# A change to a kernel

A Trainium2 kernel in raw Bass. Each change is traced through the code before it is run; then its result is given, and at the end why.

## The inputs

From the reference program:

~~~python
D_MODEL = 1024
BATCH = 1
SEQ = 128
DEPTH = 2
DEC_BATCH = 1
DEC_SEQ = 512
PAST_LEN = 128
GRID_W = 64
NORM_EPS = 1e-6
D_FF = 4 * D_MODEL
N_EVEN = (DEPTH + 1) // 2
N_ODD = DEPTH // 2
HEAD_DIM = 64
A_HEADS = 8
A_KV_HEADS = 2
A_WIDTH = A_HEADS * HEAD_DIM
A_KV_WIDTH = A_KV_HEADS * HEAD_DIM
Q_BLOCK = 128
ROPE_THETA = 10000.0
ATTN_SCALE = HEAD_DIM ** -0.5
B_HEADS = 8
B_DK = 64
B_DV = 64
B_FDIM = B_HEADS * B_DK
B_VDIM = B_HEADS * B_DV
B_CHUNK = 64
AB_SIZES = (A_WIDTH, A_KV_WIDTH, A_KV_WIDTH, B_FDIM, B_FDIM, B_FDIM, B_VDIM, B_VDIM)
AB_IN = A_WIDTH + 2 * A_KV_WIDTH + 3 * B_FDIM + 2 * B_VDIM
AB_OUT = A_WIDTH + B_VDIM
C_N = 64
C_HEADS = D_MODEL // C_N
DECAY_LORA = 64
AAA_LORA = 64
GATE_LORA = 128
LN_X_EPS = 64e-5
kernel_name = 'hybrid_dit_gqa_hgrn2_rwkv7_step'
~~~

The reference program's inputs, by name, type and shape:

~~~text
x_prompt: float32 [1, 128, 1024]
x_sample: float32 [1, 512, 1024]
cache_attn_k: float32 [1, 1, 128, 2, 64]
cache_attn_v: float32 [1, 1, 128, 2, 64]
state_hgrn_fwd: float32 [1, 1, 8, 64, 64]
state_hgrn_bwd: float32 [1, 1, 8, 64, 64]
state_rwkv_fwd: float32 [1, 1, 16, 64, 64]
state_rwkv_bwd: float32 [1, 1, 16, 64, 64]
c: float32 [1, 1024]
c_ctx: float32 [1024]
ada_w: float32 [2, 1024, 6144]
ada_b: float32 [2, 6144]
norm1_w: float32 [2, 1024]
norm2_w: float32 [2, 1024]
ab_w_in: float32 [1, 1024, 3328]
ab_w_out: float32 [1, 1024, 1024]
attn_q_norm: float32 [1, 64]
attn_k_norm: float32 [1, 64]
hgrn_lb: float32 [2, 512]
hgrn_g_norm: float32 [1, 64]
rwkv_mix: float32 [1, 6, 1024]
rwkv_wr: float32 [1, 1024, 1024]
rwkv_wk: float32 [1, 1024, 1024]
rwkv_wv: float32 [1, 1024, 1024]
rwkv_wo: float32 [1, 1024, 1024]
rwkv_w0: float32 [1, 2, 1024]
rwkv_w1: float32 [1, 2, 1024, 64]
rwkv_w2: float32 [1, 2, 64, 1024]
rwkv_a0: float32 [1, 2, 1024]
rwkv_a1: float32 [1, 2, 1024, 64]
rwkv_a2: float32 [1, 2, 64, 1024]
rwkv_g1: float32 [1, 1024, 128]
rwkv_g2: float32 [1, 128, 1024]
rwkv_k_k: float32 [1, 1024]
rwkv_k_a: float32 [1, 1024]
rwkv_r_k: float32 [1, 16, 64]
rwkv_ln_w: float32 [1, 1024]
rwkv_ln_b: float32 [1, 1024]
mlp_w1: float32 [2, 1024, 4096]
mlp_w2: float32 [2, 4096, 1024]
~~~

## The kernel

This version passes the check below. Parts that the changes do not touch are left out, as marked.

~~~python
from contextlib import ExitStack
import numpy as np
import concourse.bass as bass
from concourse import mybir
F32 = mybir.dt.float32
F32R = mybir.dt.float32r
ALU = mybir.AluOpType
ACT = mybir.ActivationFunctionType
AXX = mybir.AxisListType.X
P = 128
D = 1024
KT = D // P
NS, NP_ = 512, 128
T = NS + NP_
# ... lines 15 to 63 left out
U_X, U_H = 0, 8
# ... lines 65 to 67 left out
U_R, U_RK, U_RV, U_MID, U_XI = 16, 24, 32, 40, 43
RING = 65 * T
SLOT = 4096
ARENA = RING + 2 * SLOT
# ... lines 72 to 84 left out
def program(nc, a, o):
    with ExitStack() as ctx:
# ... lines 87 to 103 left out
        def S(name):
            if name not in sems:
                sems[name] = ctx.enter_context(nc.semaphore(name))
            return sems[name]
        def unit(u, n=1):
            return AR[:, u * T:(u + n) * T] if n == 1 else AR[:, u * T:(u + n) * T].rearrange("p (u t) -> p u t", u=n)
        def flat(off, n):
            return AR[:, off:off + n]
# ... lines 112 to 136 left out
        V, A, G = nc.vector, nc.scalar, nc.gpsimd
# ... lines 138 to 195 left out
        def load_blocks(sp, name, after=lambda i: None, skip=0):
            for i, (w, kt, n, _) in enumerate(stages[name]):
                if i < skip:
                    continue
                b = first_block[name] + i
                if b >= ADA_FIRST:
                    sp.wait_ge(S("tile_product"), tiles_upto[b - 3 if b < ADA_FIRST + 2 else b - 1])
                dst = slot(b, kt, n)
                if w in ("lora_w1", "lora_a1"):
                    src = a["rwkv_w1" if w == "lora_w1" else "rwkv_a1"][0]
                    parts = [(dst[:, :, 64 * d:64 * d + 64], src[d].rearrange("(k p) n -> p k n", p=P)) for d in range(2)]
                else:
                    parts = [(dst, w)]
                for x, y in parts:
                    sp.dma_start(x, y).then_inc(loaded(b), 16)
                after(i)
# ... lines 212 to 221 left out
        def products(pe, name, act, each=None, after=lambda n: None):
            n = first_tile[name]
            for i, (_, kt, cn, tiles) in enumerate(stages[name]):
# ... lines 225 to 227 left out
                for kind, j, _x in tiles:
                    pb = 2 * (n % 2)
                    if n - first_tile[name] >= 2:
                        pe.wait_ge(S("tile_evacuated"), n - 1)
# ... lines 232 to 253 left out
                    last.then_inc(S("tile_product"), 1)
# ... lines 255 to 321 left out
                act.wait_ge(S("tile_product"), fast_n[f - 2][0] + 1)
# ... lines 323 to 348 left out
            last.then_inc(S("tile_product"), 1)
# ... lines 350 to 356 left out
            act.wait_ge(S("tile_product"), (first_tile["ada1"] + LATE.index((l, b)) if late(l, b) else first_tile["ada0"] + b) + 1)
# ... lines 358 to 373 left out
        def ada_dve(dve, step, l, b0, b1):
# ... lines 375 to 386 left out
            V.memset(SML[:, 20:21], 0.0).then_inc(S("tile_evacuated"), b1 - b0)
        norms = [0]
        NORM_AT = [(24, 25, 26), (U_S, U_S + 1, U_S + 5), (16, 17, 18), (U_S, U_S + 1, U_S + 5)]
        def norm_square(act, i, k, ready, count, first_half=None):
# ... lines 391 to 394 left out
            if first_half:
                c0, after = first_half
                A.activation(to[:, c0:T], x[:, c0:T], ACT.Square)
                act.wait_ge(S(ready), after)
# ... lines 399 to 523 left out
        def mlp_sp(sp, l):
            for n, (grp, kind, b) in enumerate(BLOCKS):
                g = NBLK * l + n
                if n >= 2:
# ... lines 528 to 530 left out
                    else:
                        sp.wait_ge(S("slot_low"), 28 * group_n(l, before) + max(x for x, (d, _j) in enumerate(PREPARED) if d == i) + 1)
# ... lines 533 to 639 left out
        def weight_sums(dve, l, grp, i, part):
            g, n = NBLK * l + 8 * grp + 4 + i, 3 * (4 * group_n(l, grp) + i)
            w = quarters(g)
            if n:
                dve.wait_ge(S("slot_low"), 28 * group_n(l, grp - (i == 0)) + SUMS_DONE[i - 1][part])
# ... lines 645 to 648 left out
            else:
                dve.wait_ge(S("weight_sums"), n + part)
                V.tensor_tensor(SUMS[:, 1 + part], SUMS[:, part], w[:, (0, 2)[part - 1]], ALU.add).then_inc(S("weight_sums"), 1)
# ... lines 652 to 666 left out
        def mlp_act(act, step, l):
# ... lines 668 to 679 left out
            def sums_high(grp, b, part):
                act.wait_ge(S("hidden_sums"), 2 * (4 * group_n(l, grp) + b) + part + 1)
# ... lines 682 to 712 left out
        def mlp_dve(dve, step, l):
# ... lines 714 to 716 left out
            def hidden(grp, b):
# ... lines 718 to 729 left out
                for part in range(2):
                    dve.wait_ge(S("hidden_high"), 4 * n + 3 + part)
                    o = slice(4 + 2 * part, 6 + 2 * part)
                    V.tensor_tensor(HBL[:, b, o, :], h[:, o, :], HBH[:, b, 3 + 2 * part:5 + 2 * part, :], ALU.subtract).then_inc(S("hidden_split"), 1)
# ... lines 734 to 807 left out
        def in_dve(dve, step):
# ... lines 809 to 813 left out
            f0 = fast_first["in"]
            fast_low(dve, f0)
            dve.wait_ge(S("in_split"), KT)
            dve.wait_ge(S("tile_product"), fast_n[f0][0])
# ... lines 818 to 821 left out
            for n in range(n0 + 11, n0 + 31):
# ... lines 823 to 829 left out
                if U_F <= x < U_F + 8:
                    dve.wait_ge(S("tile_evacuated"), n + 1)
                    p = (x - U_F) % 4
                    V.tensor_scalar(unit(x), unit(x), LB[:, 5, p:p + 1], LB[:, 4, p:p + 1], ALU.mult, ALU.add)
                elif i >= 23:
                    dve.wait_ge(S("gate_sigmoid"), i - 22)
                    V.tensor_tensor(in_halves(unit(x)), halves(2 * (n % 2)), in_halves(unit(U_S + n % 2)), ALU.mult).then_inc(S("tile_evacuated"), 1)
        def out_x(name, k):
            return unit((U_MIX if name == "out0" else U_R) + k)
        def residual_dve(dve, name, gate):
            ADA = ADAS[:, int(name[-1]), :, :]
            X = unit(U_X, 8)
            f0 = fast_first[name]
# ... lines 843 to 847 left out
            for n, _, (_, j, m) in tile_list(name):
                dve.wait_ge(S("tile_product"), n + 1)
# ... lines 850 to 853 left out
                ins.then_inc(S("tile_evacuated"), 1)
# ... lines 855 to 859 left out
        def out_splits_act(act, step, name):
            f0 = fast_first[name]
# ... lines 862 to 866 left out
            for k in range(KT):
                if k < 6:
                    fast_high(act, f0 + 2 + k)
                norm_square(act, i, k, "tile_evacuated", first_tile[name] + k + 1)
# ... lines 871 to 873 left out
        def evac_act(act, name, func, tm_dst, after=lambda n: None, gated=lambda x: False):
            first_gated = first_tile["in"] + 23
            for n, i, (kind, j, x) in tile_list(name):
                act.wait_ge(S("tile_product"), n + 1)
                pb = 2 * (n % 2)
                if gated(x) and kind == "cm":
                    if n - first_gated >= 2:
                        act.wait_ge(S("tile_evacuated"), n - 1)
# ... lines 882 to 887 left out
                elif kind == "cm":
# ... lines 889 to 892 left out
                ins.then_inc(S("tile_evacuated"), 1)
                if n + 2 in fast_of and fast_raw(fast_of[n + 2])[0] == name:
                    fast_high(act, fast_of[n + 2])
                after(n)
        VA = unit(U_VA).rearrange("p (t c) -> p t c", t=TT_)
        COS = flat((U_S + 4) * T, NS)
        SIN = flat((U_S + 4) * T + NS, NS)
        KD = flat((U_S + 4) * T + 2 * NS, 2 * 768).rearrange("p (k t) -> p k t", k=2)
        ROPED = flat((U_S + 4) * T + 2 * NS + 2 * 768, NS)
        CK = flat((U_S + 9) * T, 256).rearrange("p (a c) -> p a c", a=2)
        KOUT = flat((U_S + 9) * T + 256, 128)
# ... lines 904 to 906 left out
        def qk_act(act, step, n):
            i = n - first_tile["in"]
            if 10 <= i < 15:
                k = i - 10
                act.wait_ge(S("tile_evacuated"), n + 1)
# ... lines 912 to 924 left out
            if i == 17:
# ... lines 926 to 929 left out
                for kv in range(2):
                    r0 = 64 * kv
                    for half in range(2):
                        h = slice(64 * half, 64 * half + 64)
# ... lines 934 to 969 left out
        def qk_loads(sp):
            sp.wait_ge(S("norm_out"), KT)
            sp.dma_start(flat((U_S + 4) * T, 2 * NS), a["rope"]).then_inc(S("rope_loaded"), 16)
# ... lines 973 to 976 left out
        HALF = [slice(0, 64), slice(64, 128)]
# ... lines 978 to 981 left out
        def attn_pe(pe):
            def scores(m):
# ... lines 984 to 986 left out
                for c0, n, b in ((0, NS, 0), (NS, NP_, 1)) if t < 4 else ((T, NP_, 0),):
                    for h, r in enumerate(HALF):
# ... lines 989 to 999 left out
            def values(m):
# ... lines 1001 to 1005 left out
                vc = slice(64 * (hp // 2), 64 * (hp // 2) + 64)
                for j in range(kt):
                    v = VA[:, 4, vc] if t == 4 else (VA[:, j, vc] if j < 4 else CK[:, 1, vc])
                    for h, r in enumerate(HALF):
# ... lines 1010 to 1087 left out
        h0 = U_H * T
        HGM = flat(h0, 1024).rearrange("p (s d h c) -> p s d h c", s=2, d=2, h=2)
        HKT = flat(h0 + 1024, 512).rearrange("p (s d c) -> p s d c", s=2, d=2)
        HS = flat(h0 + 1536, 2 * 2 * 11 * 64).rearrange("p (s d x v) -> p s d x v", s=2, d=2, x=11)
        HS2 = flat(h0 + 1536 + 2816, 128).rearrange("p (d v) -> p d v", d=2)
        HDEC = flat(h0 + 1536 + 2944, 40).rearrange("p (s d c) -> p s d c", s=2, d=2)
# ... lines 1094 to 1101 left out
        def hgrn_pe(pe):
            def scores(m):
# ... lines 1104 to 1107 left out
                for d in range(2):
                    t = tile_of(i, d)
                    for h in range(2):
                        r = slice(64 * h, 64 * h + 64)
# ... lines 1112 to 1123 left out
            def increments(m):
# ... lines 1125 to 1130 left out
                for d in range(2):
                    t = tile_of(i, d)
                    for x in range(2):
                        c = x if d == 0 else 1 - x
                        cr = slice(64 * c, 64 * c + 64)
                        for h in range(2):
                            r = slice(64 * h, 64 * h + 64)
# ... lines 1138 to 1140 left out
            def outputs(m):
# ... lines 1142 to 1147 left out
                for d in range(2):
                    t = tile_of(i, d)
                    for h, r in enumerate(HALF):
                        mm(PS[r, 3, 128 * d:128 * d + 128], VB[:, t, 128 * p + 64 * h:128 * p + 64 * h + 64],
                           HGM[:, m % 2, d, h, :], start=d == 0, stop=False, shared=True)
                for d in range(2):
                    t = tile_of(i, d)
                    for x in range(2):
                        c = x if d == 0 else 1 - x
                        for h, r in enumerate(HALF):
# ... lines 1158 to 1170 left out
            for m in range(NH_):
# ... lines 1172 to 1180 left out
                elif m + 1 < NH_:
# ... lines 1182 to 1345 left out
        def hgrn_sp(sp):
            def load(p):
                if p >= 2:
                    sp.wait_ge(S("hgrn_out_psum"), 5 * (p - 1))
                for d, n in enumerate(("state_hgrn_fwd", "state_hgrn_bwd")):
# ... lines 1351 to 1358 left out
                    load(p + 2)
            load(0)
            load(1)
# ... lines 1362 to 1368 stand in the diff
                    span[0] += n
                    return span[0] - n
            raise AssertionError("the arena is full")
        def take(n):
            return flat(take_at(n), n)
        XI = [unit(U_XI, 8), unit(U_XI + 8, 8)]
        def blocks4(w=1):
            return take(256 * w).rearrange("p (d w h x) -> p d w h x", d=2, w=w, h=2)
        NSLOT = NCH + 2
        ard_at, bkd_at = take_at(2 * NSLOT * 128), take_at(2 * NSLOT * 128)
        ARD = [flat(ard_at + NSLOT * 128 * d, NSLOT * 128).rearrange("p (c x) -> p c x", c=NSLOT) for d in range(2)]
        BKD = [flat(bkd_at + NSLOT * 128 * d, NSLOT * 128).rearrange("p (c x) -> p c x", c=NSLOT) for d in range(2)]
        st_at = take_at(2 * 11 * 64)
        ST = [flat(st_at + 704 * d, 704).rearrange("p (c v) -> p c v", c=11) for d in range(2)]
        UV = [take(512).rearrange("p (s j v) -> p s j v", s=2, j=4) for _ in range(2)]
        XV = [take(256).rearrange("p (s h v) -> p s h v", s=2, h=2) for _ in range(2)]
        XS = take(128).rearrange("p (d v) -> p d v", d=2)
# ... lines 1386 to 1400 stand in the diff
        P1, P3, IQ, IQ8, NT, Y1, Y2 = (blocks4() for _ in range(7))
        KB = [take(1024).rearrange("p (h d w x) -> p h d w x", h=2, d=2, w=2) for _ in range(2)]
        BTs = [take(512).rearrange("p (h d w x) -> p h d w x", h=2, d=2, w=2) for _ in range(2)]
        R, K = unit(U_R, 8), unit(U_RK, 8)
        RV = unit(U_RV, 8).rearrange("p u t -> p (u t)").rearrange("p (t c) -> p t c", t=TT_)
        MID = unit(U_MID, 3)
        SQ2, RT2 = YS, YS
        MIXES = [(1, 0, 1), (4, 1, 2), (5, 2, 3), (3, 3, 5), (0, 5, 7), (2, 7, 9)]
        def stage_of_block(i):
            return next(s for s, (_, b0, b1) in enumerate(MIXES) if b0 <= i < b1)
        def proj_tiles_upto(s):
            return first_tile["proj"] + sum(len(b[3]) for b in stages["proj"][:MIXES[s][2]])
        def scale_act(act, s, k):
            mrow = MIXES[s][0]
            if k == 0:
                act.wait_ge(S("mix_weights"), 1)
                if s >= 2:
                    act.wait_ge(S("tile_product"), proj_tiles_upto(s - 2))
            act.wait_ge(S("norm_out"), 2 * KT + k + 1)
            A.activation(XI[s % 2][:, k, :], unit(U_H, 8)[:, k, :], ACT.Identity, scale=OMM[:, 8 * mrow + k:8 * mrow + k + 1])\
                .then_inc(S("mix_scaled"), 1)
        def proj_act(act, n):
            for s in range(4):
                if n + 1 == proj_tiles_upto(s):
                    for k in range(KT):
                        scale_act(act, s + 2, k)
        def mix_dve(dve, step, s, k):
            H, xi, c = unit(U_H, 8), XI[s % 2], R_MIX + 8 * MIXES[s][0] + k
            dve.wait_ge(S("mix_scaled"), KT * s + k + 1)
            for g, (t0, n) in enumerate(GROUPS):
# ... lines 1431 to 1433 left out
            ins.then_inc(S("mixed_input"), 1)
        def mix_split(dve, step, s, k):
            x, r = XI[s % 2][:, k, :], s - 4
            dve.wait_ge(S("mixed_input"), KT * s + k + 1)
# ... lines 1438 to 1444 stand in the diff
            f0 = fast_first["proj"]
            for k in range(KT):
                mix_dve(dve, step, 4, k)
                mix_split(dve, step, 4, k)
            fast_low(dve, f0)
            fast_low(dve, f0 + 1)
            for k in range(KT):
                mix_dve(dve, step, 5, k)
                mix_split(dve, step, 5, k)
                if k < 6:
# ... lines 1455 to 1460 stand in the diff
        B_PR = {k: i + 1 for i, k in enumerate(("KB", "D", "N", "XV", "Y1", "BT", "Y2", "Y3"))}
        A_VE = {k: i + 1 for i, k in enumerate(("QD", "QO", "IQ8", "P3"))}
        A_SC = {k: i + 1 for i, k in enumerate(("Q2", "Q4"))}
        A_PO = {k: i + 1 for i, k in enumerate(("P1", "IQ2", "IQ4"))}
        B_VE = {k: i + 1 for i, k in enumerate(("KB", "Y1", "Y2", "Y3"))}
        B_SC = {k: i + 1 for i, k in enumerate(("D", "N", "XV", "BT"))}
# ... lines 1467 to 1493 left out
        ACT_ORDER = ("k_sum", ("y1", -1), "decays2", ("B1", 1), ("A1", 2), "u0", "decays4", "prompt", "bonus", ("decays1", 1), "a", ("B2", 1),
                     "state", "w", ("A2", 2), ("k_square", 1), ("BT", 1), ("decays0", 1), "u1", ("decays3", 1), ("mean", 1), ("var", 1), "final")
        POOL_ORDER = (("A2", 1), ("x1", -1), ("G", 2), ("B0", 1), "x0", ("A1", 2))
        def run_iteration(n, order, tasks, side=None, aux={}):
            for entry in order:
# ... lines 1499 to 1503 left out
                if what in ASIDE:
                    i, q = ASIDE[what]
                    if m % 5 == i and 0 <= m // 5 + q < 8:
                        side((what, m // 5 + q))
                elif what in aux:
# ... lines 1509 to 1511 left out
                elif what[0] in "xusy":
# ... lines 1513 to 1519 left out
        FIRST_ASIDE = [(x, 0) for x in ("prompt", "w", "a", "k_sum")]
        LORA = ("prompt", "w", "a")
        LAST_ASIDE = [(x, 7) for x in ("final", "mean", "var", "gate")]
        def evacuated(eng, item):
            kind, q = item
            sem, val = {"GR": ("b_vector", 4 * q + B_VE["KB"]), "BT": ("b_scalar", 4 * q + B_SC["BT"]), "final": ("rwkv_final", q + 1), "mean": ("rwkv_centred", q + 1),
                        "var": ("rwkv_y_rs", q + 1), "gate": ("rwkv_pair_done", q + 1), "prompt": ("rwkv_sig", 3 * q + 1),
                        "w": ("rwkv_sig", 3 * q + 2), "a": ("rwkv_sig", 3 * q + 3),
# ... lines 1528 to 1530 left out
        def rwkv_pe(pe):
# ... lines 1532 to 1535 left out
            def head_sums(rhs):
                for b, (t0, n) in enumerate(GROUPS):
                    for h, r in enumerate(HALF):
                        ins = mm(PS[r, 6 + b, 0:n], CON[r, C_BD64 + 64 * h:C_BD64 + 64 * h + 64], rhs[r, t0:t0 + n])
                return ins
            def lora(w, c0, t0, n):
                for d, r in enumerate(HALF):
                    for h in range(2):
                        ins = mm(PS[HALF[h], 6 + d, c0:c0 + n], LW[r, w, 64 * h:64 * h + 64], MID[r, w, t0:t0 + n])
                return ins
            def side(item):
                kind, q = item
                if before[0]:
                    evacuated(pe, before[0])
                before[0] = item
                if kind in LORA:
                    pe.wait_ge(S("rwkv_weights"), 64 * (q + 1))
                    if kind == "prompt":
                        lora(0, 0, NS, NP_)
                        lora(1, NP_, NS, NP_).then_inc(S("rwkv_lora"), 1)
                    else:
                        lora("wa".index(kind), 0, 0, NS).then_inc(S("rwkv_lora"), 1)
                elif kind == "k_sum":
                    pe.wait_ge(S("rwkv_k_square"), q + 1)
                    head_sums(SQ).then_inc(S("rwkv_k_sum"), 1)
                elif kind == "state":
                    for d in range(2):
                        for h, r in enumerate(HALF):
                            ins = mm(PS[r, 6, 64 * d:64 * d + 64], STL[r, d, :], CON[r, 64 * h:64 * h + 64])
                    ins.then_inc(S("rwkv_state_psum"), 1)
                elif kind == "final":
                    pe.wait_ge(S("rwkv_state"), 2 * (5 * q + 5))
                    for d in range(2):
                        for h, r in enumerate(HALF):
                            ins = mm(PS[r, 6, 64 * d:64 * d + 64], ST[d][r, 10, :], CON[r, 64 * h:64 * h + 64])
                    ins.then_inc(S("rwkv_final_psum"), 1)
                elif kind == "mean":
                    pe.wait_ge(S("rwkv_ysum"), q + 1)
                    head_sums(YS).then_inc(S("rwkv_mean"), 1)
                elif kind == "var":
                    pe.wait_ge(S("rwkv_yc_square"), q + 1)
                    head_sums(SQ2).then_inc(S("rwkv_var"), 1)
                elif kind == "gate":
                    pe.wait_ge(S("rwkv_gate_weights"), 16 * (q + 1))
                    wide(G2[:, q % 2, :], MID[:, 2, :]).then_inc(S("rwkv_gate"), 1)
                elif kind == "bonus":
                    pe.wait_ge(S("rwkv_bonus_raw"), q + 1)
                    head_sums(BN[q % 2]).then_inc(S("rwkv_bonus_psum"), 1)
                elif kind == "values":
                    for t in range(TT_):
                        ins = nc.tensor.transpose(pair(6)[:, 128 * t:128 * t + 128], RV[:, t, 128 * q:128 * q + 128], ident)
                    ins.then_inc(S("rwkv_values_psum"), 1)
# ... lines 1588 to 1606 left out
            def units_of(m):
                for hh, d, h in ALL8:
                    yield hh, d, h, place(m // 5, chunk(m % 5, d, hh))
# ... lines 1610 to 1673 left out
            def each_dh(n, s):
                for d in range(2):
                    hh = s if d == 0 else 1 - s
                    for h in range(2):
                        yield d, h, hh, chunk(n % 5, d, hh)
# ... lines 1679 to 1701 left out
            def walk_s(n, s):
# ... lines 1703 to 1705 left out
                    mm(PS[HALF[h], 4 + d, 192 + 64 * hh:256 + 64 * hh], UV[n % 2][:, s, 2 * d + h, :], KB[n % 2][:, h, d, hh, 64:128],
                       start=False, stop=True, shared=True)
                for d, h, hh, c in each_dh(n, s):
# ... lines 1709 to 1716 stand in the diff
            for n in range(-4, NB + 2):
# ... lines 1718 to 1723 stand in the diff
                if tables[0] != "log and exp":
                    log_exp_tables()
                tables[0] = "log and exp"
            def side(item):
                kind, q = item
                if kind in LORA:
                    tables[0] = "sigmoid"
                    if q:
                        act.wait_ge(S("rwkv_bonus_raw"), q)
                        act.wait_ge(S("rwkv_staged"), 5 * q)
                    act.wait_ge(S("rwkv_lora"), 3 * q + LORA.index(kind) + 1)
                    for w in range(2) if kind == "prompt" else ("wa".index(kind),):
                        for d in range(2):
                            col = (R_W0, R_A0)[w] + 8 * d + q
                            bias = PC[:, 1, col:col + 1]
                            if kind == "prompt":
                                ins = A.activation((SW, AD)[w][d][:, NS:T], PS[:, 6 + d, NP_ * w:NP_ * w + NP_], ACT.Sigmoid, bias=bias)
                            else:
                                ins = A.activation((SW, AD)[w][d][:, 0:NS], PS[:, 6 + d, :], ACT.Sigmoid, bias=bias)
                    ins.then_inc(S("rwkv_sig"), 1)
                elif kind == "k_sum":
                    log_exp()
                    act.wait_ge(S("rwkv_k_max"), q + 1)
                    step(A.activation(RT, RT, ACT.Ln, scale=64.0 * LN_LIFT))
                    A.activation(RT, RT, ACT.Exp, scale=-0.5, bias=EPSC[:, 2:3]).then_inc(S("rwkv_k_rs"), 1)
                elif kind == "state":
                    act.wait_ge(S("rwkv_state_psum"), q + 1)
                    for d in range(2):
                        ins = A.activation(ST[d][:, 7 * d, :], PS[:, 6, 64 * d:64 * d + 64], ACT.Copy)
                    ins.then_inc(S("rwkv_state_in"), 1)
                elif kind == "final":
                    act.wait_ge(S("rwkv_final_psum"), q + 1)
                    if q:
                        act.wait_ge(S("rwkv_final_out"), 64 * q)
                    A.activation(STO, PS[:, 6, 0:128], ACT.Copy).then_inc(S("rwkv_final"), 1)
                elif kind == "mean":
                    act.wait_ge(S("rwkv_centred"), q + 1)
                    A.activation(SQ2, K[:, q, :], ACT.Square).then_inc(S("rwkv_yc_square"), 1)
                elif kind == "bonus":
                    act.wait_ge(S("rwkv_bonus_psum"), q + 1)
                    A.activation(BN[q % 2], pair(6), ACT.Copy, scale=64.0).then_inc(S("rwkv_bonus"), 1)
                elif kind == "var":
                    log_exp()
                    act.wait_ge(S("rwkv_var"), q + 1)
                    step(A.activation(RT2, pair(6), ACT.Ln, bias=EPSC[:, 1:2]))
                    A.activation(RT2, RT2, ACT.Exp, scale=-0.5).then_inc(S("rwkv_y_rs"), 1)
            def k_square(q):
                if q:
                    act.wait_ge(S("rwkv_staged"), 5 * q)
                A.activation(SQ, K[:, q, :], ACT.Square, scale=PC[:, 1, R_KK + q:R_KK + q + 1]).then_inc(S("rwkv_k_square"), 1)
            def decays(q, i):
# ... lines 1775 to 1777 left out
                elif i == 4 and q >= 2:
                    act.wait_ge(S("rwkv_s_psum"), 2 * 5 * (q - 1))
                log_exp()
                if i == 0:
                    ends = BCS[:, 63:63 + 2 * (T - 63)].rearrange("p (d y) -> p d y", d=2)[:, :, 0:T - 63:64]
                    A.activation(PE_[:, q % 2], ends, ACT.Exp, scale=-DECAY)
                A.activation(slots2(ard_at, q, i, 64, 64), tiles2(BCS, i), ACT.Exp, scale=-DECAY)
                step(A.activation(slots2(ard_at, q, i, 0, 0), tiles2(SWS, i), ACT.Exp, scale=-DECAY))
                A.activation(tiles2(BCS, i), tiles2(BCS, i), ACT.Exp, scale=DECAY).then_inc(S("rwkv_decays"), 1)
# ... lines 1787 to 1807 left out
            def walk_u(n, s):
                k = 2 * n + s
                act.wait_ge(S("rwkv_u_psum"), k + 1)
                for z, r in enumerate(HALF):
                    ins = A.activation(UV[n % 2][r, s, 2 * z:2 * z + 2, :], PS[r, 4:6, 64:128], ACT.Copy)
                ins.then_inc(S("rwkv_u"), 1)
            def walk_y(n, s):
                act.wait_ge(S("rwkv_state"), 2 * n + 2)
                if n >= 5:
                    act.wait_ge(S("rwkv_ysum"), n // 5)
# ... lines 1818 to 1826 stand in the diff
            aux = {"k_square": (0, 1, k_square), "decays0": (2, 1, decays, 0), "decays1": (3, 1, decays, 1),
                   "decays2": (3, 1, decays, 2), "decays3": (4, 1, decays, 3), "decays4": (4, 1, decays, 4)}
            for n in range(-4, NB + 2):
# ... lines 1830 to 1835 stand in the diff
            def pcol(row, q):
                return PC[:, 1, row + q:row + q + 1]
            def cum(q, d):
                dve.wait_ge(S("rwkv_sig"), 3 * q + 2)
                m = CON[:, C_SCAN:C_SCAN + T] if d == 0 else CON[:, C_SCAN + T:C_SCAN:-1]
                x, y = (SW[d], BC[d]) if d == 0 else (SW[d][:, ::-1], BC[d][:, ::-1])
                step(V.tensor_tensor_scan(y, m, x, 0.0, ALU.mult, ALU.add))
                V.tensor_tensor(SW[d], BC[d], SW[d], ALU.subtract).then_inc(S("rwkv_cum"), 1)
            def k_max(q):
                dve.wait_ge(S("rwkv_k_sum"), q + 1)
                V.tensor_scalar(RT, pair(6), 1e-24 / 64, None, ALU.max).then_inc(S("rwkv_k_max"), 1)
            def keys(q, part):
                if part == 0:
                    step(V.tensor_scalar(oka, pcol(R_KA, q), -1.0, 1.0, ALU.mult, ALU.add))
                    dve.wait_ge(S("rwkv_k_rs"), q + 1)
                    if q:
                        dve.wait_ge(S("rwkv_staged"), 5 * q)
                    step(V.scalar_tensor_tensor(KKN, K[:, q, :], pcol(R_KK, q), RT, ALU.mult, ALU.mult))
                elif part == 1:
                    dve.wait_ge(S("rwkv_sig"), 3 * q + 3)
                    for d in range(2):
                        V.scalar_tensor_tensor((SQ, RT)[d], KKN, -1.0, AD[d], ALU.mult, ALU.mult)
                elif part == 2:
                    for d in range(2):
                        step(V.tensor_scalar(AD[d], AD[d], pcol(R_KA, q), oka, ALU.mult, ALU.add))
                else:
                    for d in range(2):
                        step(V.tensor_tensor(AD[d], AD[d], K[:, q, :], ALU.mult))
            def staging(q, i):
# ... lines 1865 to 1867 left out
                V.tensor_tensor(aa, aa, tiles2(KKN, i), ALU.mult)
                V.tensor_tensor(slots2(bkd_at, q, i, 0, 64), tiles2(KKA, i), tiles2(BCS, i), ALU.mult)
                V.tensor_tensor(slots2(bkd_at, q, i, 64, 0), tiles2(ADS, i), tiles2(BCS, i), ALU.mult).then_inc(S("rwkv_staged"), 1)
# ... lines 1871 to 1914 left out
            def side(item):
                kind, q = item
                if kind == "k_sum":
                    k_max(q)
                elif kind == "mean":
                    dve.wait_ge(S("rwkv_mean"), q + 1)
                    V.tensor_tensor(K[:, q, :], YS, pair(6), ALU.subtract).then_inc(S("rwkv_centred"), 1)
                elif kind == "gate":
                    dve.wait_ge(S("rwkv_gate"), q + 1)
                    V.tensor_tensor(R[:, q, :], K[:, q, :], pair(6), ALU.mult).then_inc(S("rwkv_pair_done"), 1)
                elif kind == "values":
                    dve.wait_ge(S("rwkv_bonus"), q + 1)
                    dve.wait_ge(S("rwkv_values_psum"), q + 1)
                    V.tensor_tensor(BN[q % 2], BN[q % 2], pair(6), ALU.mult).then_inc(S("rwkv_bonus_v"), 1)
# ... lines 1929 to 1932 left out
            def y_norm(q, part):
                YC = K[:, q, :]
                if part == 0:
# ... lines 1936 to 1940 left out
                    dve.wait_ge(S("rwkv_bonus_v"), q + 1)
                    step(V.tensor_tensor(YC, YC, BN[q % 2], ALU.add))
            def bonus_raw(q):
# ... lines 1944 to 1954 stand in the diff
            aux = {"cum0": (0, 1, cum, 0), "cum1": (1, 1, cum, 1), "keys0": (1, 1, keys, 0),
                   "keys1": (1, 1, keys, 1), "keys2": (1, 1, keys, 2), "keys3": (2, 1, keys, 3), "bonus_raw": (3, 1, bonus_raw),
                   "staging0": (2, 1, staging, 0), "staging1": (3, 1, staging, 1), "staging2": (3, 1, staging, 2),
                   "staging3": (4, 1, staging, 3), "staging4": (4, 1, staging, 4),
                   "y_sum": (0, -1, y_sum), "y_norm0": (2, -1, y_norm, 0), "y_norm1": (2, -1, y_norm, 1)}
            for n in range(-4, NB + 2):
                run_iteration(n, DVE_ORDER, tasks, side, aux)
            y_sum(7)
            side(("mean", 7))
# ... lines 1964 to 1969 stand in the diff
            i64 = con(C_I64, 64).unsqueeze(1).unsqueeze(1).broadcast_to([P, 2, 2, 64])
            def s2(n, s):
# ... lines 1972 to 1976 left out
                at = pe_at + 20 * ((n // 5) % 2) + cs[0]
# ... lines 1978 to 1980 left out
            def start(m):
                pool.wait_ge(S("a_vector"), 4 * m + A_VE["QD"])
                for d, r in enumerate(HALF):
# ... lines 1984 to 1998 left out
            def values(m):
# ... lines 2000 to 2002 left out
                for z in range(2):
                    for part in range(2):
                        d = 1 - z
                        ins = G.tensor_copy(UV[m % 2][HALF[z], step_of(d, part), 2 * d:2 * d + 2, :],
                                            RV[HALF[part], tile_of(i, d), 128 * q:128 * q + 128].rearrange("p (h v) -> p h v", h=2))
                        if (z, part) != (1, 1):
# ... lines 2009 to 2014 left out
            pool.wait_ge(S("rwkv_prompt_zero"), 1)
            tasks = dict(G=start, A1=squares, A2=fourths, B0=values)
# ... lines 2017 to 2034 stand in the diff
                    for d in range(2):
                        for h in range(2):
                            r = slice(64 * h, 64 * h + 64)
                            sp.dma_start(o["rwkv"][d][0, 0, 2 * p + h], STO[r, 64 * d:64 * d + 64]).then_inc(S("rwkv_final_out"), 16)
# ... lines 2039 to 2046 left out
        XROWS = flat(16 * T, TT_ * D).rearrange("p (t d) -> p t d", t=TT_)
        PROWS = flat(U_S * T, 3 * 128).rearrange("p (w c) -> p w c", w=3)
# ... lines 2049 to 2073 left out
        def setup_pe(pe):
# ... lines 2075 to 2086 left out
            for w, n in enumerate((P, R1, R2)):
# ... lines 2088 to 2105 left out
        def setup_dve(dve, step):
# ... lines 2107 to 2110 left out
            for w, n in enumerate((P, R1, R2)):
# ... lines 2112 to 2153 left out
        def _(sp):
            load_input(sp)
            load_rows(sp)
            load_blocks(sp, "ada0")
            load_blocks(sp, "in", lambda i: qk_loads(sp) if i == 1 else None)
# ... lines 2159 to 2161 left out
            sp.wait_ge(S("kv_stored"), 32)
            sp.wait_ge(S("stage_done"), 4 * 2)
            hgrn_sp(sp)
# ... lines 2165 to 2171 stand in the diff
            load_blocks(sp, "out1", skip=1)
            sp.wait_ge(S("rwkv_final_out"), 8 * 64)
            mlp_sp(sp, 1)
            out_sp(sp)
        def act_h(i, k):
            return unit(U_H + k)
        @block.tensor
        def _(pe):
# ... lines 2180 to 2182 left out
            products(pe, "in", act_h, each=lambda i, k: pe.wait_ge(S("norm_out"), k + 1), after=lambda n: qk_pe(pe, n))
# ... lines 2184 to 2188 left out
            products(pe, "out0", lambda i, k: unit(U_MIX + k))
            norm_pe(pe, 1)
            stage_end(pe, "pe")
# ... lines 2192 to 2201 stand in the diff
            stage_end(pe, "pe")
            mlp_pe(pe, 1)
            stage_end(pe, "pe")
            out_pe(pe)
        @block.vector
        def _(dve):
# ... lines 2208 to 2222 left out
            stage_end(dve, "dve")
            norm_dve(dve, 1)
            mlp_dve(dve, step, 0)
# ... lines 2226 to 2234 stand in the diff
            norm_dve(dve, 3)
            mlp_dve(dve, step, 1)
            stage_end(dve, "dve")
        @block.scalar
        def _(act):
# ... lines 2240 to 2259 left out
            mlp_act(act, step, 0)
            stage_end(act, "act")
            norm_act(act, step, 2, 0)
# ... lines 2263 to 2273 stand in the diff
            norm_act(act, step, 3, 1)
            mlp_act(act, step, 1)
            stage_end(act, "act")
# ... lines 2277 to 2297 left out
_IN = ["x_prompt", "x_sample", "cache_attn_k", "cache_attn_v", "state_hgrn_fwd", "state_hgrn_bwd", "state_rwkv_fwd",
       "state_rwkv_bwd", "c", "c_ctx", "ada_w", "ada_b", "norm1_w", "norm2_w", "ab_w_in", "ab_w_out", "attn_q_norm",
       "attn_k_norm", "hgrn_lb", "hgrn_g_norm", "rwkv_mix", "rwkv_wr", "rwkv_wk", "rwkv_wv", "rwkv_wo", "rwkv_w0",
       "rwkv_w1", "rwkv_w2", "rwkv_a0", "rwkv_a1", "rwkv_a2", "rwkv_g1", "rwkv_g2", "rwkv_k_k", "rwkv_k_a", "rwkv_r_k",
# ... lines 2302 to 2305 left out
def kernel(**inputs):
# ... lines 2307 to 2315 left out
    o = {"y_prompt": outs["y_prompt"], "y_sample": outs["y_sample"], "k": outs["new_attn_k"], "v": outs["new_attn_v"],
         "hgrn": (outs["new_hgrn_fwd"], outs["new_hgrn_bwd"]), "rwkv": (outs["new_rwkv_fwd"], outs["new_rwkv_bwd"])}
# ... lines 2318 to 2320 left out
~~~

## The check

Each version is built for the chip and then run in the instruction-level simulator with its race detector on. The run must end, and the outputs must be finite and agree with the reference within bounds. A version can fail by a data race, a semaphore race, a deadlock, NaN or inf, wrong values, a read of memory that it has not written, or a refusal by the build. The simulator fills memory that was never written with NaN and refuses most reads of bytes that still belong to an earlier tile. The race detector takes semaphore waits and drains, with what follows from them, as order. Queue order serves between TensorE's matmuls and transposes, except in the row-tile case below; on another engine it does not order a compute instruction's write after an earlier compute instruction's read, whatever the distance. It also counts as data races, when nothing orders them, two engines on one PSUM bank and 32-partition quadrant, reads included; two matmuls from different row tiles of one tiling mode into one bank and quadrant; and two Pool instructions in which different Q7 cores both read or both write the same 16 partitions, the cores being counted from each operand's start partition. A wait on an engine's compute instruction covers its earlier compute instructions. Most reads of SBUF or PSUM bytes last written under another tensor's name are refused, padding included.

## Change 1, to the kernel above

~~~diff
--- before.py
+++ after.py
@@ -1362,7 +1362,8 @@
             load_blocks(sp, "ada1", lambda i: final({9: 0, 14: 1, 18: 2}[i]) if i in (9, 14, 18) else None)
             load_blocks(sp, "out0")
             final(3)
-        spans = [[U_H * T, (U_H + 8) * T], [(U_MID + 3) * T, ARENA]]
+        AHEAD = 59 * T + 2736
+        spans = [[U_H * T, (U_H + 8) * T], [(U_XI + 8) * T, AHEAD], [AHEAD + 1088, ARENA]]
         def take_at(n):
             for span in spans:
                 if span[1] - span[0] >= n:
@@ -1386,15 +1387,15 @@
         S2 = take(128).rearrange("p (d v) -> p d v", d=2)
         YD = [take(T) for _ in range(2)]
         BN = [take(T) for _ in range(2)]
-        SWS, BCS, ADS, KKA = take(2 * T), take(2 * T), take(2 * T), take(2 * T)
+        SWS, BCS, ADS, KKA = (flat((U_XI + 2 * x) * T, 2 * T) for x in range(4))
         SW, BC, AD = ([x[:, 0:T], x[:, T:2 * T]] for x in (SWS, BCS, ADS))
-        KKN, (SQ, RT) = take(T), (KKA[:, 0:T], KKA[:, T:2 * T])
+        KKN, (SQ, RT) = flat(AHEAD, T), (KKA[:, 0:T], KKA[:, T:2 * T])
         YS = take(T)
-        STL = take(128).rearrange("p (d k) -> p d k", d=2)
+        STL = flat(AHEAD + T, 128).rearrange("p (d k) -> p d k", d=2)
         STO = take(128)
-        LW = take(256).rearrange("p (w c) -> p w c", w=2)
+        LW = flat(AHEAD + T + 128, 256).rearrange("p (w c) -> p w c", w=2)
         G2 = take(256).rearrange("p (s c) -> p s c", s=2)
-        pe_at = take_at(64)
+        pe_at = AHEAD + T + 384
         PE_ = flat(pe_at, 40).rearrange("p (s d c) -> p s d c", s=2, d=2)
         QD, A1, A2, DD = blocks4(2), blocks4(2), blocks4(3), blocks4(2)
         QO, TTs = ([blocks4(), blocks4()] for _ in range(2))
@@ -1438,7 +1439,18 @@
             step(V.tensor_copy(PROJ_T[:, 0, :], x))
             step(V.tensor_tensor(PROJ_L[r][:, k, :], x, PROJ_T[:, 0, :], ALU.subtract))
             V.tensor_copy(PROJ_H[r][:, k, :], x).then_inc(S("fast_x"), 1)
-        def proj_dve(dve, step):
+        KEY_TILE = proj_tiles_upto(4)
+        def proj_pe_after(side, n):
+            for i, item in enumerate(FIRST_ASIDE):
+                if n == KEY_TILE + 1 + i:
+                    side(item)
+        def proj_act_after(side, k_square, n):
+            if n == KEY_TILE:
+                k_square(0)
+            for i, item in enumerate(FIRST_ASIDE):
+                if n == KEY_TILE + 1 + i:
+                    side(item)
+        def proj_dve(dve, step, cum, k_max, keys):
             for s in range(1, 4):
                 for k in range(KT):
                     mix_dve(dve, step, s, k)
@@ -1455,6 +1467,13 @@
                     fast_low(dve, f0 + 2 + k)
             for f in range(f0 + 8, f0 + 16):
                 fast_low(dve, f)
+                if f == f0 + 12:
+                    cum(0, 0)
+                    cum(0, 1)
+                elif f == f0 + 14:
+                    k_max(0)
+            for part in range(4):
+                keys(0, part)
         NB = 40
         UNITS = [(d, h) for d in range(2) for h in range(2)]
         A_PR = {k: i + 1 for i, k in enumerate(("Q", "Q2", "Q4", "P3"))}
@@ -1709,8 +1728,7 @@
                     ins = mm(PS[HALF[h], 4 + d, 128:192], BTs[n % 2][:, h, d, hh, :], UV[n % 2][:, s, 2 * d + h, :],
                              start=False, stop=True, shared=True)
                 ins.then_inc(S("rwkv_s_psum"), 1)
-            for item in FIRST_ASIDE:
-                side(item)
+            yield side
             tasks = dict(G=gram, A1=squares, A2=fourths, A3=eighths, B1=diagonal, B2=off_diagonal, GR=read_keys,
                          B3=first_block, BT=turn_keys, B4=second_block, B5=third_block)
             tasks.update(x=walk_x, u=walk_u, s=walk_s)
@@ -1718,6 +1736,7 @@
                 run_iteration(n, PE_ORDER, tasks, side)
             for item in LAST_ASIDE:
                 side(item)
+            yield
         def rwkv_act(act, step):
             tables = [None]
             def log_exp():
@@ -1818,9 +1837,7 @@
                 for d in range(2):
                     t = tile_of(n % 5, d)
                     A.activation(YD[d][:, 128 * t:128 * t + 128], PS[:, 4 + d, 192:320], ACT.Copy).then_inc(S("rwkv_y"), 1)
-            k_square(0)
-            for item in FIRST_ASIDE:
-                side(item)
+            yield side, k_square
             decays(0, 0)
             tasks = dict(A1=squares, A2=fourths, B1=diagonal, B2=off_diagonal, BT=turn_keys)
             tasks.update(dict(u=walk_u, y=walk_y))
@@ -1830,6 +1847,7 @@
                 run_iteration(n, ACT_ORDER, tasks, side, aux)
             for item in LAST_ASIDE:
                 side(item)
+            yield
         def rwkv_dve(dve, step):
             i64 = con(C_I64, 64).unsqueeze(1).unsqueeze(1).broadcast_to([P, 2, 2, 64])
             oka = SML[:, 16:17]
@@ -1944,11 +1962,7 @@
                 step(V.tensor_tensor(BN[q % 2], AD[0], AD[1], ALU.add))
                 V.scalar_tensor_tensor(BN[q % 2], BN[q % 2], pcol(R_RK, q), R[:, q, :], ALU.mult, ALU.mult)\
                     .then_inc(S("rwkv_bonus_raw"), 1)
-            cum(0, 0)
-            cum(0, 1)
-            k_max(0)
-            for part in range(4):
-                keys(0, part)
+            yield cum, k_max, keys
             staging(0, 0)
             tasks = dict(G=gram, GR=read_keys, B3=lambda m: block(m, "Y1", Y1), B4=lambda m: block(m, "Y2", Y2), B5=third_block, A3=eighths)
             tasks.update(dict(x=walk_x, s=walk_s))
@@ -1964,6 +1978,7 @@
             y_norm(7, 0)
             y_norm(7, 1)
             side(("gate", 7))
+            yield
         def rwkv_pool(pool, step):
             def units(x):
                 return con(C_I64, 64)[x].unsqueeze(1).broadcast_to([x.stop - x.start, 2, 64])
@@ -2017,18 +2032,21 @@
             tasks.update(dict(x=s2))
             for n in range(-4, NB + 2):
                 run_iteration(n, POOL_ORDER, tasks)
+        def rwkv_weights(sp, q):
+            c = slice(128 * q, 128 * q + 128)
+            if q:
+                sp.wait_ge(S("rwkv_sig"), 3 * q)
+                sp.wait_ge(S("rwkv_state_psum"), q)
+            for w, n in enumerate(("rwkv_w2", "rwkv_a2")):
+                sp.dma_start(LW[:, w, :], a[n][0, :, :, c].rearrange("d k n -> (d k) n")).then_inc(S("rwkv_weights"), 16)
+            for d, n in enumerate(("state_rwkv_fwd", "state_rwkv_bwd")):
+                sp.dma_start(STL[:, d, :], a[n][0, 0, 2 * q:2 * q + 2].rearrange("h v k -> (h v) k"))\
+                    .then_inc(S("rwkv_weights"), 16)
         def rwkv_sp(sp):
             for q in range(10):
                 c = slice(128 * q, 128 * q + 128)
-                if q < 8:
-                    if q:
-                        sp.wait_ge(S("rwkv_sig"), 3 * q)
-                        sp.wait_ge(S("rwkv_state_psum"), q)
-                    for w, n in enumerate(("rwkv_w2", "rwkv_a2")):
-                        sp.dma_start(LW[:, w, :], a[n][0, :, :, c].rearrange("d k n -> (d k) n")).then_inc(S("rwkv_weights"), 16)
-                    for d, n in enumerate(("state_rwkv_fwd", "state_rwkv_bwd")):
-                        sp.dma_start(STL[:, d, :], a[n][0, 0, 2 * q:2 * q + 2].rearrange("h v k -> (h v) k"))\
-                            .then_inc(S("rwkv_weights"), 16)
+                if 0 < q < 8:
+                    rwkv_weights(sp, q)
                 if q >= 2:
                     p = q - 2
                     sp.wait_ge(S("rwkv_final"), p + 1)
@@ -2165,7 +2183,7 @@
             sp.wait_ge(S("stage_done"), 4 * 4)
             mlp_sp(sp, 0)
             sp.wait_ge(S("stage_done"), 4 * 6)
-            load_blocks(sp, "proj")
+            load_blocks(sp, "proj", lambda i: rwkv_weights(sp, 0) if i == 6 else None)
             sp.wait_ge(S("stage_done"), 4 * 7)
             rwkv_sp(sp)
             sp.wait_ge(S("stage_done"), 4 * 8)
@@ -2192,10 +2210,13 @@
             mlp_pe(pe, 0)
             norm_pe(pe, 2)
             stage_end(pe, "pe")
+            rwkv = rwkv_pe(pe)
+            rwkv_side = next(rwkv)
             products(pe, "proj", lambda i, k: XI[stage_of_block(i) % 2][:, k, :],
-                     each=lambda i, k: pe.wait_ge(S("mixed_input"), KT * stage_of_block(i) + k + 1))
+                     each=lambda i, k: pe.wait_ge(S("mixed_input"), KT * stage_of_block(i) + k + 1),
+                     after=lambda n: proj_pe_after(rwkv_side, n))
             stage_end(pe, "pe")
-            rwkv_pe(pe)
+            next(rwkv)
             stage_end(pe, "pe")
             products(pe, "out1", lambda i, k: unit(U_R + k))
             norm_pe(pe, 3)
@@ -2226,9 +2247,10 @@
             stage_end(dve, "dve")
             V.tensor_scalar(OMM, PC[:, 1, R_MIX:R_MIX + 48], -1.0, 1.0, ALU.mult, ALU.add).then_inc(S("mix_weights"), 1)
             norm_dve(dve, 2)
-            proj_dve(dve, step)
+            rwkv = rwkv_dve(dve, step)
+            proj_dve(dve, step, *next(rwkv))
             stage_end(dve, "dve")
-            rwkv_dve(dve, step)
+            next(rwkv)
             stage_end(dve, "dve")
             residual_dve(dve, "out1", 16)
             stage_end(dve, "dve")
@@ -2263,11 +2285,13 @@
             scale_act(act, 0, KT - 1)
             for k in range(KT):
                 scale_act(act, 1, k)
+            rwkv = rwkv_act(act, step)
+            rwkv_side, rwkv_square = next(rwkv)
             evac_act(act, "proj", lambda u: {U_MID: ACT.Tanh, U_MID + 2: ACT.Sigmoid}.get(u, ACT.Copy),
                      lambda kind, j, t: (RV[:, t, 512 * j:512 * j + 512], 512),
-                     lambda n: proj_act(act, n))
+                     lambda n: (proj_act(act, n), proj_act_after(rwkv_side, rwkv_square, n)))
             stage_end(act, "act")
-            rwkv_act(act, step)
+            next(rwkv)
             stage_end(act, "act")
             out_splits_act(act, step, "out1")
             stage_end(act, "act")
~~~

### Trace

1. The hunks, in order.
- Spans: `AHEAD = 59*T + 2736`. The second span becomes [51T, AHEAD] and a third, [AHEAD+1088, ARENA], is added.
- `SWS, BCS, ADS, KKA` become fixed at units 43 to 50. `KKN`, `STL`, `LW`, `PE_` are fixed from AHEAD.
- `KEY_TILE`, `proj_pe_after` and `proj_act_after` are new. `proj_dve` gains `cum`, `k_max`, `keys` for pair 0.
- `rwkv_pe`, `rwkv_act`, `rwkv_dve` become generators. The opening work for pair 0 moves into the projection stage.
- `rwkv_weights` is split out, with q = 0 loaded after block 6 of "proj".
- The engine blocks call `next` before the projection and again after it.

2. Does the arena still fit? T = 640, so AHEAD = 40496. The spans are [0, 5120], [32640, 40496] = 7856 floats, and [41584, 49792] = 8208.
- Span 0: `ard_at` takes 3072 (NSLOT = 12 with ten chunks), `st_at` 1408, one `UV` 512, `XS` 128. It is full.
- Span 1: `bkd_at` 3072, `UV` 512, `XV` 512, `S2` 128, `YD` 1280, `BN` 1280, `YS` 640, `STO` 128, `G2` 256, total 7808 of 7856.
- Span 2: `QD, A1, A2, DD` 2304, `QO, TTs` 1024, seven `blocks4` 1792, `KB` 2048, `BTs` 1024, total 8192 of 8208.
It fits, with 16 floats (64 bytes) spare in span 2. The fixed block is 640 + 128 + 256 + 64 = 1088, which matches the gap and ends 16 floats below RING.

3. Which bytes are written during the projection? `SWS` to `KKA` lie over XI[0]; `KKN`, `STL`, `LW` lie at AHEAD, past XI[1], which ends at 59T. Blocks 5 and 6 are stage 4 (XI[0]); blocks 7 and 8 are stage 5 (XI[1]). KEY_TILE is the first stage 5 tile. ACT reaches `after(KEY_TILE)` past `act.wait_ge(S("tile_product"), n + 1)`, so every stage 4 product has ended. That orders ACT's writes of XI[0] after PE's reads of it, and the DVE split that fed PE came earlier still. The places of `PROJ_L` and `PROJ_T` are left out, so their distance from AHEAD cannot be checked here.

4. Can the new interleaving deadlock? PE after KEY+1 waits `rwkv_weights` at 64. SP issues those four DMAs after block 6, before the loads of blocks 7 and 8, so this does not depend on later PE work.
- `prompt`: PE raises `rwkv_lora` to 1 after KEY+1. ACT evacuates KEY+1, meets it and raises `rwkv_sig` to 1.
- `w`: PE after KEY+2 waits `rwkv_sig` 1, then raises `rwkv_lora` to 2. ACT answers after evacuating KEY+2 with 2.
- `a`: the same exchange at KEY+3 gives 3.
- `k_sum`: PE after KEY+4 waits `rwkv_sig` 3 and `rwkv_k_square` 1. ACT then waits `rwkv_k_max`, which DVE raises after `fast_low(dve, f0 + 14)`.
The tile for f0+14 is KEY+6. ACT's `fast_high` for it runs at n = KEY+4, before `after(n)`. DVE's `cum` waits `rwkv_sig` 2, already obtainable before f0+13 is needed. No cycle appears.

5. PSUM: `lora` and `head_sums` write banks 6 and 7, while `products` uses `pb = 2 * (n % 2)`, banks 0 to 3. In `lora`, row half d writes bank 6+d only, so two row tiles do not share a bank. Between successive items `evacuated(pe, before[0])` makes PE wait for the reader. MID was evacuated far earlier, and the `tile_evacuated` wait of the product loop covers it.

6. What does the first moved ACT instruction read? At n = KEY_TILE, `evac_act` runs `ins`, the activation that fills unit U_RK, which is K[:, 0, :], and `ins.then_inc(S("tile_evacuated"), 1)`. Next comes `fast_high(act, fast_of[n + 2])` for f0+10. `proj_act` does nothing, because `n + 1` matches no `proj_tiles_upto(s)` for s below 4. Then `k_square(0)` issues `A.activation(SQ, K[:, q, :], ACT.Square, ...)`. Its only wait sits under `if q:`, and q is 0.

So ACT reads K[:, 0, :] behind its own write. Is there a wait on that write? The one visible in the `fast_high` area, `act.wait_ge(S("tile_product"), fast_n[f - 2][0] + 1)`, with f-2 = f0+8 asks for the product of KEY_TILE itself. That was already met before the evacuation, and that product waits for no evacuation later than that of KEY-2. Nothing PE or DVE has raised by then follows from KEY_TILE's evacuation: PE first needs it at tile KEY+2.

7. Is ACT's queue enough? The Trainium skill's VectorE page states that a same-engine read after write is not made safe by issue order, and its measured stale reads include a ScalarE accumulator output used by the next op. The printed code agrees. `qk_act` issues `act.wait_ge(S("tile_evacuated"), n + 1)` before touching a tile just evacuated by the same engine, and `k_sum` wraps its Ln in `step` before the Exp that reads it. The detector takes waits and drains as order. Neither `evac_act` nor `fast_high` receives `step`. The rest of `fast_high` is left out, but its visible wait concerns PE.

Before the change, `stage_end(act, "act")` and its cross-engine boundary stood between the evacuation and `k_square(0)`. The move removed that boundary and put no wait on `tile_evacuated` at KEY_TILE+1 in its place.

8. The remaining moved reads. `keys(0, 0)` on DVE reads K[:, 0, :] after `rwkv_k_rs` 1, raised by an ACT instruction later than the evacuation, so it is ordered. `keys(0, 1)` overwrites SQ after PE's `head_sums(SQ)`, ordered through `rwkv_k_sum` and `k_max`. `cum(0, d)` reads SW after `rwkv_sig` 2. The DMAs into `LW` and `STL` are fully counted at 64. Any instruction that the generators emit before `yield` in left-out lines cannot be judged.

9. Weighing. Space closes, in span 2 by 16 floats, and the handshakes and PSUM banks close. The open point is certain on every schedule: one ACT activation writes K[:, 0, :], and `k_square(0)` reads it on ACT with no wait or drain visible between. It would be met at KEY_TILE, before the later pair 0 steps, and be reported as a data race in SBUF. What tempers this is the unseen body of `fast_high`.

Verdict before the run: it fails with a data race (chance of passing: 22 in 100).

### Result

The version failed with a data race.

~~~text
RaceCondition: Single-core race (core 0)
READ(arena_49) without proper synchronization with prior op WRITE(arena_49) which is Activation instruction #722, but this READ is only synchronized with Activation instructions through #719.
Prior Instruction I-28106 : ACT Activation wait:S[tile_product]>=85 out=[dt.float32@arena_49_set+15360:[[49792, 128], [1, 640]]] in=[dt.float32@psum_set:[[4096, 128], [512, 2], [1, 320]], 0, 1, 0] func=ActivationFunctionType.Copy  update:S[tile_evacuated]++1
Current Instruction I-28110 : ACT Activation out=[dt.float32@arena_49_set+31360:[[49792, 128], [1, 640]]] in=[dt.float32@arena_49_set+15360:[[49792, 128], [1, 640]], 0, dt.float32@param_cols_set+208:[[384, 128], [1, 1]], 0] func=ActivationFunctionType.Square  update:S[rwkv_k_square]++1
~~~

## Trying a fix

Steps 6 and 7 found it. I-28106 is KEY_TILE's evacuation (`tile_product` 85, so KEY_TILE is 84) into 15360 = 24 × 640, U_RK; I-28110 is `k_square(0)`. Its READ is ordered through #719, not #722, and needs `tile_evacuated` at 85.

~~~diff
--- before.py
+++ after.py
@@ -1790,4 +1790,6 @@
                 if q:
                     act.wait_ge(S("rwkv_staged"), 5 * q)
+                else:
+                    act.wait_ge(S("tile_evacuated"), KEY_TILE + 1)
                 A.activation(SQ, K[:, q, :], ACT.Square, scale=PC[:, 1, R_KK + q:R_KK + q + 1]).then_inc(S("rwkv_k_square"), 1)
             def decays(q, i):
~~~

The evacuation of KEY_TILE brings `tile_evacuated` to 85 and needs nothing later, so the wait orders the square after it and adds no cycle; later increments follow the wait on ACT. No space or count changes. The remaining risk is a second fault in the later pair 0 steps that the first hid: likely places are the left-out positions of PROJ_L and PROJ_T, or PSUM use in left-out lines. The visible handshakes close. Chance of passing: 80 in 100.

The patched version passed the check.

The pass confirms that the wait closes the one reported race and that no second fault lay behind it under this check; the patched version was not run on a chip. It cures the fault: ACT waits for the Copy to complete before the square reads. It gives up only the overlap of those two instructions, and nothing of the change. The same wait just before `k_square(0)` in `proj_act_after` would also serve.

## Why change 1 failed

The deciding rule comes from the message and the stated check: on one engine other than TensorE, a read needs a wait or drain after the write. In the kernel before the change, `stage_end(act, "act")` stood between that evacuation and `k_square(0)`; its body is not printed.

Chip harm is unclear. The Trainium skill measures stale same-engine reads mainly on VectorE, where one intervening op removes them. What `fast_high` issues between the two instructions is left out.

The trace in hindsight. The forecast was right, and for the right cause: step 6 named the pair and step 7 the rule. One detail is false: step 2 prints span 0 as [0, 5120], but `U_H` is 8, so it is [5120, 10240]. Its size of 5120 floats is right, so the fit stands. The result settles the doubt about `fast_high`: nothing in it ordered the read. The pass of the patched version shows no deadlock or space fault under this check. Step 2's ten chunks, step 5's early MID evacuation and step 7's "cross-engine boundary" rested on left-out lines, as did the unseen places of `PROJ_L` and `PROJ_T` in step 3.

To carry over. When work is moved from behind a stage boundary into an evacuation callback, check that its first read of the tile just evacuated is ordered after that evacuation by a semaphore wait or a drain, or by what follows from one, even when the same engine does both.
